# A change to a kernel

A Trainium2 kernel in Tile. Each change is traced through the code before it is run; then its result is given, and at the end why.

## The inputs

From the reference program:

~~~python
D_MODEL = 1024
BATCH = 1
SEQ = 1024
DEPTH = 1
HEAD_DIM = 64
FOX_HEADS = 8
NSA_HEADS = 8
NSA_KV_GROUPS = 2
NSA_REP = NSA_HEADS // NSA_KV_GROUPS
CMP_BLOCK = 32
CMP_STRIDE = 16
CMP_HIDDEN = 256
SLC_BLOCK = 64
SLC_TOPK = 16
WINDOW = 512
Q_BLOCK = 128
REL_BUCKETS = 32
REL_MAX_DIST = 128
D_FF = 4 * D_MODEL
RMS_EPS = 1e-6
NEG_INF = -1e30
FORCED_SCORE = 1e4
SCALE = HEAD_DIM ** -0.5
FOX_W = FOX_HEADS * HEAD_DIM
NSA_W = NSA_HEADS * HEAD_DIM
KV_W = NSA_KV_GROUPS * HEAD_DIM
IN_SPLITS = (FOX_W, FOX_W, FOX_W, FOX_HEADS,
             NSA_W, KV_W, KV_W, KV_W, KV_W, KV_W, KV_W, 3 * NSA_HEADS,
             D_MODEL, D_MODEL)
IN_WIDTH = sum(IN_SPLITS)
kernel_name = "hybrid_fox_nsa_gated_block"
_drawn_inputs = setup_inputs
def setup_inputs(seed: int = 0) -> dict:
    key = jax.random.key(seed)
    ks = jax.random.split(key, 20)
    def w(k, shape, fan_in):
        return jax.random.normal(k, shape, jnp.float32) * fan_in ** -0.5
    def gain(k, shape):
        return 1.0 + 0.05 * jax.random.normal(k, shape, jnp.float32)
    nrm = lambda k, shape: jax.random.normal(k, shape, jnp.float32)
    L = DEPTH
    return {
        "x": nrm(ks[0], (BATCH, SEQ, D_MODEL)),
        "rel_bias_table": 0.5 * nrm(ks[1], (REL_BUCKETS, NSA_HEADS)),
        "g_attn": gain(ks[2], (L, D_MODEL)),
        "w_in": w(ks[3], (L, D_MODEL, IN_WIDTH), D_MODEL),
        "b_forget": 3.0 + 0.5 * nrm(ks[4], (L, FOX_HEADS)),
        "cmp_pe_k": 0.5 * nrm(ks[5], (L, CMP_BLOCK, HEAD_DIM)),
        "cmp_w1_k": w(ks[6], (L, CMP_BLOCK * HEAD_DIM, CMP_HIDDEN), CMP_BLOCK * HEAD_DIM),
        "cmp_w2_k": w(ks[7], (L, CMP_HIDDEN, HEAD_DIM), CMP_HIDDEN),
        "cmp_pe_v": 0.5 * nrm(ks[8], (L, CMP_BLOCK, HEAD_DIM)),
        "cmp_w1_v": w(ks[9], (L, CMP_BLOCK * HEAD_DIM, CMP_HIDDEN), CMP_BLOCK * HEAD_DIM),
        "cmp_w2_v": w(ks[10], (L, CMP_HIDDEN, HEAD_DIM), CMP_HIDDEN),
        "w_br_fox": w(ks[11], (L, FOX_W, D_MODEL), FOX_W),
        "w_br_nsa": w(ks[12], (L, NSA_W, D_MODEL), NSA_W),
        "w_out": w(ks[13], (L, D_MODEL, D_MODEL), D_MODEL),
        "g_mlp": gain(ks[14], (L, D_MODEL)),
        "w_ff1": w(ks[15], (L, D_MODEL, D_FF), D_MODEL),
        "w_ff2": w(ks[16], (L, D_FF, D_MODEL), D_FF),
        "g_final": gain(ks[17], (D_MODEL,)),
    }
def setup_inputs(seed=0):
    import zlib
    import numpy as np
    out = dict(_drawn_inputs(seed))
    spreads = {}
    factors = {'g_attn': 3.498, 'cmp_pe_k': 7.772}
    for name, (base, spread) in spreads.items():
        noise = np.random.default_rng([zlib.crc32(name.encode()), seed]).standard_normal(out[name].shape)
        drawn = base * np.exp(spread * noise) if base else spread * noise
        out[name] = __import__('jax').numpy.asarray(drawn.astype(out[name].dtype))
    for name, factor in factors.items():
        out[name] = (out[name] * factor).astype(out[name].dtype)
    return out
~~~

## The kernel

This version passes the check below. Parts that the changes do not touch are left out, as marked.

~~~python
import math
from contextlib import ExitStack, nullcontext
import numpy as np
import concourse.bass as bass
import concourse.tile as tile
from concourse import mybir
from concourse.masks import make_identity
F32 = mybir.dt.float32
FR = mybir.dt.float32r
BF = mybir.dt.bfloat16
AF = mybir.ActivationFunctionType
OP = mybir.AluOpType
PSUM = bass.MemoryType.PSUM
DRAM = bass.MemoryType.DRAM
P = 128
T = 1024
D = 1024
NT = 8
H = 512
HD = 64
NH = 8
# ... lines 22 to 24 left out
CPAD = 64
# ... lines 26 to 47 left out
def ap(t, off, dims):
    return bass.AP(tensor=t.tensor, offset=t.offset + off, ap=dims)
class Steps:
    def __init__(self):
        self.steps, self.late, self.ws = [], [], []
    def add(self, cost, fn, w=None):
        if w is not None:
            self.ws.append((len(self.steps), w))
        self.steps.append((cost, fn))
        if cost:
            for e in self.late:
                e[0] -= cost
            while self.late and self.late[0][0] <= 0:
                _, c, f, w = self.late.pop(0)
                self.add(c, f, w)
    def after(self, wait, cost, fn, w=None):
        if self.late:
            wait = max(wait, self.late[-1][0])
        self.late.append([wait, cost, fn, w])
# ... lines 67 to 75 left out
    out, i, j, ca, cb = [], 0, 0, 0, 0
# ... lines 77 to 87 left out
    for _, f in steps:
        f()
MM = 216.0
TR = 108.0
class Kernel:
# ... lines 93 to 96 left out
    def pools(self):
        tc, ctx = self.tc, self.ctx
        self.cp = ctx.enter_context(tc.tile_pool(name="const", bufs=1))
        self.small = ctx.enter_context(tc.tile_pool(name="small", bufs=2))
        self.dp = ctx.enter_context(tc.tile_pool(name="dram", bufs=1, space=DRAM))
        self.ps = ctx.enter_context(tc.tile_pool(name="ps", bufs=1, space=PSUM))
        self.wp = ctx.enter_context(tc.tile_pool(name="wp", bufs=2))
        self.big = ctx.enter_context(tc.tile_pool(name="big", bufs=4))
        self.accs = self.ps.tile([P, H], F32, tag="A", bufs=1, name="accs")
        self.an = 0
    def psS(self, name):
        return self.ps.tile([P, H], F32, tag="S", bufs=3, name=name)
    def psT(self, name):
        return self.ps.tile([P, H], F32, tag="T", bufs=2, name=name)
    def psA(self, name):
        self.an ^= 1
        return self.accs[:, self.an * 256:self.an * 256 + 256]
    def psP(self, name):
        return self.ps.tile([P, H], F32, tag="Pj", bufs=2, name=name)
    def mm(self, *a, **k):
        self.last = self.nc.tensor.matmul(*a, **k)
    def tr(self, *a, **k):
        self.last = self.nc.tensor.transpose(*a, **k)
    def wadd(self, parts, name, shape=(8, P), pool=None, gates=False, now=False):
        self.wq.append((parts, name, shape, pool, gates))
        if now:
            self.place(len(self.wq) - 1)
        return len(self.wq) - 1
# ... lines 125 to 130 left out
        for _, w in sorted(st.ws):
# ... lines 132 to 160 left out
    RAW, SPL = 2, 3
    early = {}
    wcap = 3
    VT, VTN = 2, 3
    def wget(self, w):
        n = self.wpos[w]
        self.wload(n + 1)
        self.wsplit(n)
        self.wload(n + self.RAW)
        self.wsplit(n + 1)
        self.wload(n + 1 + self.RAW)
        return self.wdone[n]
# ... lines 173 to 194 left out
        rows = tmp.tile([32, P], F32, tag="ot", bufs=3, name="rows")
        nc.sync.dma_start(rows[0:16], a["cmp_pe_k"].rearrange("l (t s) d -> (l t) (s d)", s=2))
        nc.sync.dma_start(rows[16:32], a["cmp_pe_v"].rearrange("l (t s) d -> (l t) (s d)", s=2))
        pt = self.psA("rowsT")
# ... lines 199 to 223 left out
        return self.big.tile([P, 8, H], dtype, tag="big", name=name)
# ... lines 225 to 229 left out
    def turn_tile(self, y, half, j, name, psf=None):
        nc = self.nc
        hi, lo = self.hT[half]
# ... lines 233 to 241 left out
    def proj(self, st, n, half, name, done, psf=None, parts=1):
        nc = self.nc
        box = {}
# ... lines 245 to 261 left out
    def proj_half(self, st, n, half, name, done, psf=None):
# ... lines 263 to 269 left out
        one = self.small.tile([P, 1], F32, tag="ss", name="warm")
# ... lines 271 to 283 left out
        for _ in range(self.WARM):
# ... lines 285 to 287 left out
        gb = fp.tile([P, T], F32, tag="cb", bufs=1, name="g_attn_b")
# ... lines 289 to 291 left out
        self.wgate = self.wp.tile([P, 8, P], FR, tag="wh", bufs=self.SPL, name="wh_g")
# ... lines 293 to 327 left out
        q0, q1 = split(qs[0], self.AT0), split(qs[1], self.AT1_)
# ... lines 329 to 343 left out
        box = {}
# ... lines 345 to 366 left out
                self.gate = cp.tile([P, NT, 24], F32, name="gate")
# ... lines 368 to 402 left out
            on = self.att.tile([8, T], F32, tag="cb", bufs=1, name="on")
# ... lines 404 to 416 left out
        first = lambda: self.tc.high_priority(offset=self.PRIO)
# ... lines 418 to 425 left out
        for half in range(2):
# ... lines 427 to 435 left out
        pt = self.psA("rel")
# ... lines 437 to 441 left out
        self.farb = self.cp.tile([P, NH], F32, name="farb")
# ... lines 443 to 453 left out
        self.w_d = self.dp.tile([8, 32, 768], F32, name="w_d")
# ... lines 455 to 462 left out
        self.y_d = self.dp.tile([8, 16, 128], F32, name="y_d")
        nc.sync.dma_start(self.y_d, y)
    def q_pair(self, st, c0, name, out, bufs, psf=None):
        nc = self.nc
        n = self.wadd([(None, self.wcols(c0))], name)
        def done(half, ps):
            if half == 0:
                out["q"] = [self.att.tile([P, T], FR, tag="Q", bufs=bufs, name=f"Q{name}_{j}") for j in range(2)]
            c = slice(half * H, half * H + H)
            for j, q in enumerate(out["q"]):
                own = slice(64 * j, 64 * j + 64)
                oth = slice(64 - 64 * j, 128 - 64 * j)
                nc.scalar.activation(q[own, c], ps[own], AF.Copy, scale=-SCALE)
                nc.vector.scalar_tensor_tensor(q[oth, c], ps[own], -SCALE, q[own, c].bitcast(F32),
                                               OP.mult, OP.subtract)
        for half in range(2):
            self.proj_half(st, n, half, name, lambda ps, half=half: done(half, ps), psf)
    def k_pair(self, st, parts, name, alloc, late=None):
        nc = self.nc
        n = self.wadd(parts, name)
        box = {}
        def done(half, ps):
            if half == 0:
                box["k"] = alloc()
            c = slice(half * H, half * H + H)
            for j, (kk, ll) in enumerate(box["k"]):
                own = slice(64 * j, 64 * j + 64)
                oth = slice(64 - 64 * j, 128 - 64 * j)
                nc.scalar.copy(kk[own, c], ps[own])
                nc.scalar.copy(kk[oth, c], ps[own])
                nc.vector.tensor_sub(ll[own, c], ps[own], kk[own, c].bitcast(F32))
                nc.gpsimd.tensor_scalar(ll[oth, c], ll[own, c].bitcast(F32), 1.0, 1.0, op0=OP.mult, op1=OP.mult)
        for half in range(2):
# ... lines 496 to 502 left out
    def v_pair(self, st, parts, name, out, bufs, psf=None, pool=None):
        nc = self.nc
        n = self.wadd(parts, name, pool=pool)
        box = {}
        def done(half, ps):
            if half == 0:
                out["v"] = self.att.tile([P, NT, 2, P], FR, tag="V", bufs=bufs, name=f"V{name}")
            vt = self.att.tile([P, H], F32, tag="vt", bufs=self.VT, name=f"vt{name}{half}")
            nc.scalar.copy(vt, ps)
            box[half] = vt
# ... lines 513 to 521 left out
        for half in range(2):
# ... lines 523 to 527 left out
    def compress(self, st, c0, w1, w2, pecol, name, last):
        nc = self.nc
        n = self.wadd([(None, self.wcols(c0))], name)
        ns = [self.wadd([(None, w1[r * 512:r * 512 + 512, :].rearrange("(t p) j -> p t j", p=P))],
                        f"w1{name}{r}", shape=(4, 256)) for r in range(4)]
        box = {}
        def done(half, ps):
            if half == 0:
                box["eb"] = self.att.tile([P, 2, T], F32, tag="K", bufs=4, name=f"e_{name}")
                box["e"] = box["eb"][:, 0].rearrange("p (g m) -> p g m", g=2)
            pv = ps.rearrange("p (m s) -> p m s", s=2)
            for g in range(2):
                for s in range(2):
                    nc.scalar.copy(box["e"][64 * s:64 * s + 64, g, half * 256:half * 256 + 256],
                                   pv[64 * g:64 * g + 64, :, s])
# ... lines 543 to 585 left out
        for half in range(2):
            self.proj_half(st, n, half, name, lambda ps, half=half: done(half, ps))
        s1 = st[-1]
        s1.after(0, 0, lambda: blocks(0))
        for r in range(4):
            s1.after(s1.wait() + self.CW[0], 12 * 110, lambda r=r: mats(r), ns[r])
        s1.after(s1.wait() + self.CW[1], 2 * TR, turn)
        s1.after(s1.wait() + self.CW[1], 8 * 60, lambda: last(*box["hw"]))
# ... lines 594 to 596 left out
        self.vcmp = cp.tile([P, 2, P], FR, name="vcmp")
# ... lines 598 to 628 left out
        def done(half, ps):
            s = self.att.tile([P, H], F32, tag="vt", bufs=self.VT, name=f"sg{c0}_{f}{half}")
            nc.scalar.activation(s, ps, AF.Tanh, scale=0.5)
            nc.gpsimd.tensor_scalar(s, s, 0.5, 0.5, op0=OP.mult, op1=OP.add)
            nc.sync.dma_start(dst[f * P:(f + 1) * P, half * H:(half + 1) * H], s)
        for half in range(2):
# ... lines 635 to 644 left out
    def scores(self, steps, qf, kf, i, off, spans, name, done, diag=False):
# ... lines 646 to 672 left out
    def softmax(self, p, nm, name, gate=None):
        nc, sp = self.nc, self.small
        den = sp.tile([P, 1], F32, tag="den", bufs=8, name=f"den{name}")
        nc.scalar.activation(p, p, AF.Exp, bias=nm, scale=-1.0, accum_out=den)
        r = sp.tile([P, 1], F32, tag="rd", bufs=8, name=f"rd{name}")
        nc.vector.reciprocal(r, den)
        nc.gpsimd.tensor_scalar(p, p, r, 1.0 if gate is None else gate, op0=OP.mult, op1=OP.mult)
    def turn(self, blocks, dst, name, fold=None):
        nc = self.nc
        pt = self.psT(f"pt{name}")
# ... lines 683 to 685 left out
        th, tl = dst
        if fold is not None:
            up, dn = th[0:HD, fold], th[HD:P, fold]
# ... lines 689 to 693 left out
            src, th, tl = pt[:, rest], th[:, rest], tl[:, rest]
        else:
            src = pt[:, 0:n]
        if len(th.shape) == 3:
# ... lines 698 to 716 stand in the diff
    def row_tile(self, g, name):
# ... lines 718 to 724 stand in the diff
        state = {"first": True}
        def turn(c):
            blocks, alloc, uses, *fold = chunks[c]
            tiles = alloc()
            b = blocks()
            self.turn(b, tiles[0], f"{acc_name}_{c}", *fold)
# ... lines 731 to 745 stand in the diff
        for c in range(nch + 2):
            if c < nch:
                steps.append((4 * TR, lambda c=c: turn(c)))
            if c >= 2:
                steps.append((4 * 109, lambda c=c: mats(c - 2)))
        return steps
    def fox_unit(self, h, g, qf, kf, vf):
        nc = self.nc
        j = h % 2
        rows, s1 = {}, []
        def load_bias():
            if g == self.gorder[0]:
                self.cb = self.att.tile([P, T], F32, tag="cb", bufs=1, name=f"cb{h}")
# ... lines 759 to 761 left out
        for x, i in enumerate((2 * g, 2 * g + 1)):
            n = P * (i + 1)
            nm = f"f{h}_{i}"
            def dst(x=x, nm=nm):
# ... lines 766 to 772 left out
        chunks = []
        a = 2 * g
        def pt():
            th, tl = self.pt_tile(f"f{h}_{g}")
            return (th, tl), th, tl
        def dg():
            dh, dl = self.diag[self.dn % len(self.diag)]
            self.dn += 1
            return (dh[:, P:H], dl[:, P:H]), dh, dl
        for t in range(0, a, 2):
            chunks.append((lambda t=t: [blk(0, t), blk(1, t), blk(0, t + 1), blk(1, t + 1)], pt,
                           lambda b, t=t: [(v(t), b[1][:, 0:256], b[2][:, 0:256], 256),
                                           (v(t + 1), b[1][:, 256:512], b[2][:, 256:512], 256)]))
        chunks.append((lambda: [blk(1, a + 1), blk(0, a), blk(1, a)], dg,
# ... lines 787 to 793 stand in the diff
        for d in range(n):
            t = pool.tile([P, 2, H], FR, tag=f"diag{d}", bufs=1, name=f"diag{len(zs)}{d}")
            for z in zs:
                for x in range(2):
# ... lines 798 to 900 stand in the diff
        for c, _ in feed:
            cum.append(cum[-1] + c)
        start = [0.0]
        for u in units:
            start.append(start[-1] + sum(c for c, _ in u[0]) + sum(c for c, _ in u[1]))
        marks = [(start[v], u[2]) for v, u in enumerate(units)] + [(start[-1], len(feed))]
        self.fed, self.att_ns, self.owed = 0, 0.0, 0.0
        bounds = sorted([(max(t - self.DM * (k < len(feed)), 0.0), 0, cum[k]) for t, k in marks] +
                        [(start[min(u, len(units))], 1, cum[k]) for k, u in holds])
        def rate():
            done, lo, hi = cum[self.fed], 0.0, 1e9
            for t, kind, c in bounds:
                slope = (c - done) / max(t - self.att_ns, 500.0)
                if kind == 0 and c > done:
                    if slope > hi:
                        return hi
                    lo = max(lo, slope)
                elif kind == 1 and c >= done and t > self.att_ns:
                    if slope < lo:
                        return lo
                    hi = min(hi, slope)
            return lo
        def free():
            return self.fed < min([len(feed)] + [k for k, u in holds if self.unit < u])
        trail = []
        def one():
            self.owed -= cum[self.fed + 1] - cum[self.fed]
            self.fed += 1
            while len(trail) > 1 and trail[1][0] <= self.att_ns - self.SLACK:
                trail.pop(0)
            if trail and trail[0][0] <= self.att_ns - self.SLACK:
                with self.tc.issue_after(trail[0][1]):
                    feed[self.fed - 1][1]()
            else:
                feed[self.fed - 1][1]()
        def emit(steps):
            for c, f in steps:
                with self.tc.high_priority(offset=self.PRIO):
                    f()
                self.att_ns += c
                if c:
                    trail.append((self.att_ns, self.last.ins))
                self.owed += c * rate()
                while free() and self.owed >= 0.5 * (cum[self.fed + 1] - cum[self.fed]):
                    one()
        prev, mark = [], 0.0
        for self.unit, (s1, s2, k) in enumerate(units + [([], [], len(feed))]):
            while self.fed < k:
# ... lines 949 to 951 left out
            while prev and free() and self.att_ns + cum[self.fed] - mark < (self.LAT if self.unit > 1 else self.LAT1):
                one()
            both = interleave(s1, prev, self.LEAD)
            at = max([i for i, x in enumerate(both) if any(x is y for y in s1)], default=-1) + 1
            emit(both[:at])
            mark = self.att_ns + cum[self.fed]
            emit(both[at:])
            prev = s2
    LAT1 = 8000.0
    LEAD = 1.5
    PRIO = 1000
    SLACK = 5000.0
    def attention(self):
        nc, tc, a = self.nc, self.tc, self.a
        self.of_d = self.dp.tile([512, T], F32, name="of_d")
        self.on_d = self.dp.tile([512, T], F32, name="on_d")
        self.ga_d = self.dp.tile([D, T], F32, name="ga_d")
        self.gb_d = self.dp.tile([D, T], F32, name="gb_d")
        def fox_qkv(st, p):
# ... lines 971 to 975 left out
            psf = self.psS if len(st) == 4 else None
# ... lines 977 to 984 left out
        pairs = [fox_qkv(qs4, 0)]
        for st in qs4:
            self.commit(st)
        gl = [(O_GA, f, self.ga_d) for f in range(8)] + [(O_GB, f, self.gb_d) for f in range(8)]
        dl, holds = [0], []
# ... lines 990 to 997 left out
        f0, f2, kvs, qs = Steps(), Steps(), [{}, {}], []
        two = lambda g, c0, c1: [(slice(0, HD), self.wcols(c0 + g * HD, HD)),
                                 (slice(HD, P), self.wcols(c1 + g * HD, HD))]
        def nsa_k(st, g, late=None):
            out = kvs[g]
            def alloc():
                kst = self.att.tile([P, 2, CPAD + T], FR, tag="KS", bufs=1, name=f"ks{g}")
# ... lines 1005 to 1014 left out
        def nsa_q(st, p):
            out = {}
            self.q_pair((st,), O_NQ + p * P, f"nq{p}", out, 4, None if p else self.psS)
            qs.append(out)
        nsa_k(f0, 0)
        nsa_q(f0, 0)
        nsa_v(f0, 0)
# ... lines 1022 to 1044 stand in the diff
        while gl:
            self.branch_gate((fa, fb), *gl.pop(0))
        f2.flush()
        base = len(f2.steps)
        f2.ws += [(base + i, w) for i, w in fa.ws]
        f2.steps += fa.steps
        f2.add(0, self.load_of)
# ... lines 1052 to 1066 stand in the diff
            self.att = fp
            self.phase_a([st.steps for st in qs4])
            self.make_diag(fp, 1, (0,))
            with tc.issue_after(self.turned[1]), tc.issue_after(self.last.ins):
# ... lines 1071 to 1079 left out
            units = []
            for h in range(NH):
                o, j = pairs[h // 2], h % 2
                for g in self.gorder:
                    units.append((*self.fox_unit(h, g, lambda o=o, j=j: o["q"][j], lambda o=o, j=j: o["k"][j],
                                                 lambda o=o: o["v"]), dl[h // 2]))
# ... lines 1086 to 1104 stand in the diff
                tail += f2.steps[k][0]
            self.attend(units, f2.steps[:k], holds2, {self.ON3: lambda: self.load_on((3,))})
            run(f2.steps[k:])
    NGATE = 6
    DM = 8000.0
# ... lines 1110 to 1126 stand in the diff
        self.load_o(self.on, self.on_d, js, "on")
    def branch(self, st, wa, stage, name, of, done, wide=False):
        nc = self.nc
        for f2 in range(4):
            n = self.wadd([(None, wa[:, f2 * 256:f2 * 256 + 256].rearrange("(k p) c -> p k c", p=P))],
                          f"br{name}{f2}", shape=(4, 256))
            for fx in range(2):
                for half in range(2):
                    f = 2 * f2 + fx
                    box = {}
                    def part(i, f=f, fx=fx, half=half, n=n, box=box):
                        hi, lo = self.wget(n)
                        if i == 0:
                            box["sg"] = stage(f, half)
                            psf = self.psS if wide and (2 * f + half) % 5 > 1 else self.psP
                            box["ps"] = psf(f"br{name}{f}{half}")
                        o = of()[half]
                        mm = [(w, k + d) for ks in ((0, 1, 2), (3,)) for w, d in ((lo, 0), (hi, 4), (hi, 0))
                              for k in ks]
                        for m in range(6 * i, 6 * i + 6):
                            w, k = mm[m]
                            self.mm(box["ps"], w[:, k % 4, fx * P:(fx + 1) * P], o[:, k],
                                             start=m == 0, stop=m == 11)
                        if i == 1:
                            done(f, half, box["ps"], box["sg"])
                    for i in range(2):
                        st.add(6 * MM, lambda i=i, part=part: part(i), n)
    def branch_fox(self, st):
        nc = self.nc
        def done(f, half, ps, sg):
            nc.vector.tensor_mul(sg, ps, sg)
            nc.sync.dma_start(self.ga_d[f * P:(f + 1) * P, half * H:(half + 1) * H], sg)
        box = {}
        def stage(f, half):
            if f < self.FST:
                sg = self.att.tile([P, H], F32, tag="vt", bufs=self.VT, name=f"msf{f}{half}")
            else:
                if not box:
                    box["t"] = self.att.tile([P, 4, H], F32, tag="V", bufs=2, name="msf")
                sg = box["t"][:, 2 * (f % 2) + half]
            nc.sync.dma_start(sg, self.ga_d[f * P:(f + 1) * P, half * H:(half + 1) * H])
            return sg
        self.branch(st, self.a["w_br_fox"], stage, "f", lambda: self.of, done)
    def load_of(self):
        self.of = [self.big_tile(f"of{half}") for half in range(2)]
        self.load_o(self.of, self.of_d, range(4), "of")
    def merge(self):
# ... lines 1174 to 1178 left out
        xp = self.o4 = self.ctx.enter_context(tc.tile_pool(name="o4", bufs=8))
        box = {}
        mrg = [None, None]
        st = Steps()
        def done(f, half, ps, sg):
            sg, pf = sg
            nc.vector.tensor_mul(sg, ps, sg)
            nc.vector.tensor_add(sg, sg, pf)
            if mrg[half] is None:
                mrg[half] = (hx_tile(f"mh{half}") if half else self.big_tile("mh0"), hx_tile(f"ml{half}"))
            th, tl = (t[:, f] for t in mrg[half])
            nc.scalar.copy(th, sg)
            nc.vector.tensor_sub(tl, sg, th.bitcast(F32))
        def stage(f, half):
            if f < 2:
                if not box:
                    box["t"] = self.big_tile("msn", F32)
                c = 4 * f + 2 * half
                t = box["t"][:, c:c + 2]
            else:
                t = xp.tile([P, 2, H], F32, tag="o", name=f"msn{f}{half}")
            for x, d in enumerate((self.gb_d, self.ga_d)):
                nc.sync.dma_start(t[:, x], d[f * P:(f + 1) * P, half * H:(half + 1) * H])
            return t[:, 0], t[:, 1]
# ... lines 1203 to 1205 left out
        for r, blocks in enumerate(self.WO):
# ... lines 1207 to 1240 left out
            def part(n, i):
                u, ch = blocks[n]
                mine = [x for x in range(8) if blocks[x][1] == ch]
                first, last = n == mine[0], n == mine[-1]
                if first:
                    wide = (i < 2, ch == 1, ch == 0)[r]
                    acc[ch, i] = (self.psS if wide else self.psP)(f"wo{r}{ch}{i}")
                th, j = divmod(i, 4)
                wpart(acc[ch, i], mrg[th], wo[r, u, ch], 2 * u, slice(j * P, j * P + P), first, last)
                if last:
                    x1_done(i, ch, acc[ch, i])
# ... lines 1252 to 1265 left out
        def dest(key, j, alloc, whole=False):
# ... lines 1267 to 1325 left out
        done, self.defer = self.defer, None
# ... lines 1327 to 1332 left out
    WO = ([(u, ch) for ch in range(2) for u in range(4)],
# ... lines 1334 to 1339 left out
    LEADU = 4
# ... lines 1341 to 1370 left out
        hi = self.wp.tile([P, n, P], FR, tag="wh", bufs=self.SPL, name=f"w1h{u}{g}")
        lo = self.wp.tile([P, n, P], FR, tag="wl", bufs=self.SPL, name=f"w1l{u}{g}")
# ... lines 1373 to 1379 left out
            p, q = (self.wp.tile([P, 8, P], F32, tag="wr", bufs=self.RAW, name=f"ss{x}_{u}") for x in range(2))
# ... lines 1381 to 1424 left out
        def act(c, src=None):
            nc.scalar.activation(c, c if src is None else src, AF.Relu)
            nc.scalar.activation(c, c, AF.Square)
        def add(n, bank):
            self.added = nc.vector.tensor_add(U[n], U[bank], U[n]).ins
            act(U[n])
# ... lines 1431 to 1447 left out
            add_to("s1", nc.vector.tensor_add, "h21", "h22")
            add_to("s2", nc.vector.tensor_sub, "s1", "h11")
# ... lines 1450 to 1455 left out
        order = [(u, i) for u in range(self.LEADU) for i in range(2, 7)]
# ... lines 1457 to 1471 left out
    G = 4
# ... lines 1473 to 1477 left out
        W, ops, banks, box = {}, {}, {}, {"n": 0}
# ... lines 1479 to 1531 left out
        one = [self.psS, self.psS, self.psS, self.psX]
        two = [self.psT, self.psT, self.psP, self.psP]
# ... lines 1534 to 1595 left out
            x = self.wp.tile([P, D], F32, tag=tag, bufs=self.RAW if tag == "wr" else self.SPL, name=f"x2_{i}")
# ... lines 1597 to 1639 left out
def host_arrays(inputs):
    arrays = {}
    for name in _INS:
        a = np.ascontiguousarray(inputs[name])
        if name in _ONE_LAYER:
            a = a.reshape(a.shape[1:])
        arrays[name] = a
    arrays["onehot"] = bucket_onehot()
    return arrays
# ... lines 1649 to 1655 stand in the diff
        aps[name] = nc.dram_tensor(f"in_{name}_dram", a.shape, mybir.dt.from_np(a.dtype),
                                   kind="ExternalInput").ap()
    out = nc.dram_tensor("out_0_dram", (T, D), F32, kind="ExternalOutput").ap()
    with tile.TileContext(nc, schedule_with_timeline_sim=True) as tc:
# ... lines 1660 to 1662 left out
~~~

## The check

Each version is built for the chip and then run in the instruction-level simulator with its race detector on. The run must end, and the outputs must be finite and agree with the reference within bounds. A version can fail by a data race, a semaphore race, a deadlock, NaN or inf, wrong values, a read of memory that it has not written, or a refusal by the build. The simulator fills memory that was never written with NaN and refuses most reads of bytes that still belong to an earlier tile. Tile gives a tile its slot at its first write; tiles of one tag take their slots in the order in which the code first writes them, while other ready work may be reordered; a deadlock over slots is found when the kernel is built.

## Change 1, to the kernel above

~~~diff
--- before.py
+++ after.py
@@ -698,19 +698,22 @@
             src = src.rearrange("p (a b) -> p a b", b=th.shape[2])
         nc.scalar.copy(th, src)
         nc.vector.tensor_sub(tl, src, th.bitcast(F32))
-    def finish(self, pa, dst, j, q0, name):
-        nc = self.nc
-        own = slice(64 * j, 64 * j + 64)
-        oth = slice(64 - 64 * j, 128 - 64 * j)
+    def finish(self, pa, js, dst, q0, name):
+        nc = self.nc
         t = self.att.tile([P, 256], F32, tag="ot", bufs=3, name=f"ot{name}")
-        nc.scalar.copy(t[own], pa[oth])
-        nc.vector.tensor_add(t[own], pa[own], t[own])
+        for n, j in enumerate(js):
+            own = slice(64 * j, 64 * j + 64)
+            oth = slice(64 - 64 * j, 128 - 64 * j)
+            c = slice(256 * n, 256 * n + 256)
+            nc.scalar.copy(t[own], pa[oth, c])
+            nc.vector.tensor_add(t[own], pa[own, c], t[own])
+        rows = slice(64 * js[0], 64 * js[-1] + 64)
         if dst is not None:
-            nc.sync.dma_start(dst[:, q0:q0 + 256], t[own])
+            nc.sync.dma_start(dst[:, q0:q0 + 256], t[rows])
             return
         on, c = self.on[q0 // H], slice(q0 % H, q0 % H + 256)
-        nc.scalar.copy(on[own, 3, c], t[own])
-        nc.vector.tensor_sub(on[own, 7, c], t[own], on[own, 3, c].bitcast(F32))
+        nc.scalar.copy(on[rows, 3, c], t[rows])
+        nc.vector.tensor_sub(on[rows, 7, c], t[rows], on[rows, 3, c].bitcast(F32))
     def pt_tile(self, name):
         t = self.att.tile([P, 2, H], FR, tag="PT", bufs=3, name=f"PT{name}")
         return t[:, 0], t[:, 1]
@@ -718,7 +721,7 @@
         if g < 2:
             return self.att.tile([P, H], F32, tag="P0", bufs=2, name=name)
         return self.att.tile([P, T], F32, tag="P1", bufs=2, name=name)
-    def pv(self, chunks, acc_name, done):
+    def pv(self, chunks, acc_name, done, whole=False):
         nc = self.nc
         box = {}
         nch = len(chunks)
@@ -731,15 +734,16 @@
             box[c] = tiles
         def mats(c):
             if state["first"]:
-                box["acc"] = self.psA("acc" + acc_name)
+                box["acc"] = self.accs if whole else self.psA("acc" + acc_name)
             us = chunks[c][2](box[c])
             acc = box["acc"]
             for x, (w, th, tl, n) in enumerate(us):
                 end = c == nch - 1 and x == len(us) - 1
+                o = n(acc) if callable(n) else acc[:, 0:n]
                 if tl is not None:
-                    self.mm(acc[:, 0:n], w, tl, start=state["first"], stop=False)
+                    self.mm(o, w, tl, start=state["first"], stop=False)
                     state["first"] = False
-                self.mm(acc[:, 0:n], w, th, start=False, stop=end)
+                self.mm(o, w, th, start=False, stop=end)
             if c == nch - 1:
                 done(acc)
         steps = []
@@ -787,7 +791,7 @@
                        lambda b: [(v(a + 1), b[1][:, 0:256], b[2][:, 0:256], 256),
                                   (v(a), b[1][:, 256:512], b[2][:, 256:512], 256)]))
         dst = self.of_d[h * HD:(h + 1) * HD, :]
-        s2 = self.pv(chunks, f"f{h}_{g}", lambda acc: self.finish(acc, dst, j, g * 256, f"f{h}_{g}"))
+        s2 = self.pv(chunks, f"f{h}_{g}", lambda acc: self.finish(acc, (j,), dst, g * 256, f"f{h}_{g}"))
         return s1, s2
     def make_diag(self, pool, n, zs):
         self.diag, self.dn = [], 0
@@ -798,103 +802,98 @@
                     self.nc.gpsimd.tensor_scalar(t[:, x, z * P:(z + 1) * P], self.zero, 1.0, 1.0,
                                                  op0=OP.mult, op1=OP.mult)
             self.diag.append((t[:, 0], t[:, 1]))
-    def nsa_unit(self, h, g, qf, ksf, kwf, vf):
-        nc = self.nc
-        j, g_ = h % 2, h // 4
+    def nsa_unit(self, p, g, qf, ksf, kwf, vf):
+        nc = self.nc
+        g_ = p // 2
         rows, s1 = {}, []
+        a, b = 2 * g, 2 * g + 1
         def load_bias():
-            if g == self.order(h)[0]:
-                self.ww = self.att.tile([P, 640], F32, tag="ww", bufs=2, name=f"ww{h}")
-                for x in range(4):
-                    nc.sync.dma_start(self.ww[32 * x:32 * x + 32],
-                                      ap(self.w_d, h * 32 * 768 + 127 - 32 * x, [[767, 32], [1, 640]]))
-            rows["ww"] = self.ww
+            if g == self.order(p)[0]:
+                self.wc = self.att.tile([P, 2, 120], F32, tag="wcmp", bufs=2, name=f"wcmp{p}")
+                for x in range(8):
+                    nc.sync.dma_start(self.wc[16 * x:16 * x + 16],
+                                      ap(self.y_d, p * 4096 + 7 - x, [[128, 16], [2048, 2], [1, 120]]))
+                self.ww = []
+                for j in range(2):
+                    w = self.att.tile([P, 640], F32, tag="ww", bufs=3, name=f"ww{2 * p + j}")
+                    for x in range(4):
+                        nc.sync.dma_start(w[32 * x:32 * x + 32],
+                                          ap(self.w_d, (2 * p + j) * 32 * 768 + 127 - 32 * x, [[767, 32], [1, 640]]))
+                    self.ww.append(w)
+            rows["ww"], rows["wc"] = self.ww, self.wc
+        def row(kind, j, x, w, tag, nm):
+            if (kind, j, x) not in rows:
+                rows[kind, j, x] = self.att.tile([P, w], F32, tag=tag, bufs=2, name=nm)
+            return rows[kind, j, x]
         s1.append((0, load_bias))
-        a, b = 2 * g, 2 * g + 1
-        for x, i in enumerate((a, b)):
-            n = P * (i + 1)
-            nm = f"n{h}_{i}"
-            gt = lambda br, i=i: self.gate[:, i, 3 * h + br:3 * h + br + 1]
-            t0 = max(0, i - 4)
-            nw = P * (i + 1 - t0)
-            def dp(x=x, nm=nm):
-                if ("p", x) not in rows:
-                    rows["p", x] = self.row_tile(g, "p" + nm)
-                return rows["p", x]
-            def dw(x=x, nm=nm):
-                if ("w", x) not in rows:
-                    rows["w", x] = (self.att.tile([P, CPAD + 512], F32, tag="W0", bufs=2, name="w" + nm) if g < 2
-                                    else self.att.tile([P, CPAD + 640], F32, tag="W1", bufs=2, name="w" + nm))
-                return rows["w", x]
-            near = max(0, n - 2 * P)
-            spans = [(0, CPAD, "c", lambda i=i: self.wcmp[:, h, 56 - 8 * i:56 - 8 * i + CPAD],
-                      lambda dw=dw: dw()[:, 0:CPAD])]
-            if near:
-                spans.append((CPAD, CPAD + near, "s",
-                              lambda near=near: self.farb[:, h:h + 1].to_broadcast([P, near]), dp))
-            spans.append((CPAD + near, CPAD + n, "s", lambda n=n, near=near: rows["ww"][:, 640 - (n - near):640],
-                          lambda dp=dp, near=near: dp()[:, near:]))
-            def slc_done(m, x=x, n=n, nm=nm, gt=gt):
-                self.softmax(rows["w", x][:, 0:CPAD], m["c"], nm + "c", gt(0))
-                self.softmax(rows["p", x][:, 0:n], m["s"], nm + "s", gt(1))
-            self.scores(s1, qf, ksf, i, 0, spans, nm, slc_done)
-            self.scores(s1, qf, kwf, i, t0 * P,
-                        [(0, nw, "w", lambda nw=nw: rows["ww"][:, 640 - nw:640], lambda dw=dw: dw()[:, CPAD:])],
-                        nm + "w",
-                        lambda m, x=x, nw=nw, nm=nm, gt=gt: self.softmax(rows["w", x][:, CPAD:CPAD + nw], m["w"],
-                                                                         nm + "w", gt(2)))
-        sb = lambda x, t: rows["p", x][:, t * P:(t + 1) * P]
-        def wb(x, t):
+        for j in range(2):
+            h = 2 * p + j
+            for x, i in enumerate((a, b)):
+                n = P * (i + 1)
+                nm = f"n{h}_{i}"
+                gt = lambda br, i=i, h=h: self.gate[:, i, 3 * h + br:3 * h + br + 1]
+                t0 = max(0, i - 4)
+                nw = P * (i + 1 - t0)
+                big = g > 1
+                pw = P * ((3, 4), (7, 8))[big][x]
+                ww_ = CPAD + P * ((3, 4), (5, 5))[big][x]
+                dp = lambda j=j, x=x, pw=pw, nm=nm, big=big: row("p", j, x, pw, f"P{int(big)}{x}", "p" + nm)
+                dw = lambda j=j, x=x, w=ww_, nm=nm, big=big: row("w", j, x, w, f"W{int(big)}{0 if big else x}", "w" + nm)
+                near = max(0, n - 2 * P)
+                spans = [(0, CPAD, "c", lambda i=i, j=j: rows["wc"][:, j, 56 - 8 * i:56 - 8 * i + CPAD],
+                          lambda dw=dw: dw()[:, 0:CPAD])]
+                if near:
+                    spans.append((CPAD, CPAD + near, "s",
+                                  lambda near=near, h=h: self.farb[:, h:h + 1].to_broadcast([P, near]), dp))
+                spans.append((CPAD + near, CPAD + n, "s",
+                              lambda n=n, near=near, j=j: rows["ww"][j][:, 640 - (n - near):640],
+                              lambda dp=dp, near=near: dp()[:, near:]))
+                def slc_done(m, j=j, x=x, n=n, nm=nm, gt=gt):
+                    self.softmax(rows["w", j, x][:, 0:CPAD], m["c"], nm + "c", gt(0))
+                    self.softmax(rows["p", j, x][:, 0:n], m["s"], nm + "s", gt(1))
+                q = lambda j=j: qf(j)
+                self.scores(s1, q, ksf, i, 0, spans, nm, slc_done)
+                self.scores(s1, q, kwf, i, t0 * P,
+                            [(0, nw, "w", lambda nw=nw, j=j: rows["ww"][j][:, 640 - nw:640],
+                              lambda dw=dw: dw()[:, CPAD:])], nm + "w",
+                            lambda m, j=j, x=x, nw=nw, nm=nm, gt=gt: self.softmax(
+                                rows["w", j, x][:, CPAD:CPAD + nw], m["w"], nm + "w", gt(2)))
+        sb = lambda j, x, t: rows["p", j, x][:, t * P:(t + 1) * P]
+        def wb(j, x, t):
             t0 = max(0, a + x - 4)
-            return rows["w", x][:, CPAD + (t - t0) * P:CPAD + (t - t0 + 1) * P]
-        cb = lambda x: rows["w", x][:, 0:P]
+            return rows["w", j, x][:, CPAD + (t - t0) * P:CPAD + (t - t0 + 1) * P]
+        cb = lambda j, x: rows["w", j, x][:, 0:P]
         vs = lambda t: vf()[:, t, 0, :]
         vw = lambda t: vf()[:, t, 1, :]
-        pairs = [(lambda t=t: vs(t), lambda t=t: [sb(0, t), sb(1, t)]) for t in range(0, a + 1)]
-        pairs += [(lambda t=t: vw(t), lambda t=t: [wb(0, t), wb(1, t)]) for t in range(max(0, a - 3), a + 1)]
-        pairs += [(lambda: self.vcmp[:, g_, :], lambda: [cb(0), cb(1)])]
-        single = a >= 4
+        four = [(0, 0), (0, 1), (1, 0), (1, 1)]
+        of = lambda x: (lambda acc: acc.rearrange("p (j x q) -> p j x q", j=2, x=2)[:, :, x])
+        two = lambda t: t.rearrange("p (j q) -> p j q", j=2)
+        def pt(nb):
+            th, tl = self.pt_tile(f"n{p}_{g}")
+            return (th[:, 0:nb], tl[:, 0:nb]), th, tl
         chunks = []
-        def pt(nb):
-            th, tl = self.pt_tile(f"n{h}_{g}")
-            return (th[:, 0:nb], tl[:, 0:nb]), th, tl
-        def dg():
-            dh, dl = self.diag[self.dn % len(self.diag)]
-            self.dn += 1
-            dv = lambda t: t.rearrange("p (a b) -> p a b", b=P)[:, 1::2, :]
-            return (dv(dh), dv(dl)), dh, dl
-        x = 0
-        while x < len(pairs) or single:
-            two = pairs[x:x + 2]
-            x += len(two)
-            one = len(two) < 2 and single
-            if one:
-                single = False
-            nb = len(two) * 256 + (P if one else 0)
-            fold = slice(256 * len(two) - 256, 256 * len(two)) if x == len(pairs) and two else None
-            def blocks(two=two, one=one):
-                r = [y for t in two for y in t[1]()]
-                return r + ([wb(0, a - 4)] if one else [])
-            def uses(bx, two=two, one=one, fold=fold):
-                r = []
-                for y, t in enumerate(two):
-                    c = slice(256 * y, 256 * y + 256)
-                    r.append((t[0](), bx[1][:, c], None if c == fold else bx[2][:, c], 256))
-                if one:
-                    c = slice(256 * len(two), 256 * len(two) + P)
-                    r.append((vw(a - 4), bx[1][:, c], bx[2][:, c], P))
-                return r
-            chunks.append((blocks, lambda nb=nb: pt(nb), uses, fold))
-        chunks.append((lambda: [sb(1, b), wb(1, b)], dg,
-                       lambda bx: [(vs(b), bx[1][:, 0:256], bx[2][:, 0:256], 256),
-                                   (vw(b), bx[1][:, 256:512], bx[2][:, 256:512], 256)]))
-        dst = self.on_d[h * HD:(h + 1) * HD, :] if h < NH - 1 else None
-        s2 = self.pv(chunks, f"n{h}_{g}", lambda acc: self.finish(acc, dst, j, g * 256, f"n{h}_{g}"))
+        for t in range(a + 1):
+            chunks.append((lambda t=t: [sb(j, x, t) for j, x in four], lambda: pt(H),
+                           lambda bx, t=t: [(vs(t), bx[1], bx[2], H)]))
+        for t in range(max(0, a - 3), a + 1):
+            chunks.append((lambda t=t: [wb(j, x, t) for j, x in four], lambda: pt(H),
+                           lambda bx, t=t: [(vw(t), bx[1], bx[2], H)]))
+        chunks.append((lambda: [cb(j, x) for j, x in four], lambda: pt(H),
+                       lambda bx: [(self.vcmp[:, g_, :], bx[1], None, H)], slice(0, H)))
+        if a >= 4:
+            chunks.append((lambda: [wb(j, 0, a - 4) for j in range(2)], lambda: pt(256),
+                           lambda bx: [(vw(a - 4), two(bx[1][:, 0:256]), two(bx[2][:, 0:256]), of(0))]))
+        chunks.append((lambda: [sb(0, 1, b), sb(1, 1, b), wb(0, 1, b), wb(1, 1, b)], lambda: pt(H),
+                       lambda bx: [(vs(b), two(bx[1][:, 0:256]), two(bx[2][:, 0:256]), of(1)),
+                                   (vw(b), two(bx[1][:, 256:H]), two(bx[2][:, 256:H]), of(1))]))
+        dst = None if (p, g) in self.KEEP else self.on_d[p * P:(p + 1) * P, :]
+        s2 = self.pv(chunks, f"n{p}_{g}", lambda acc: self.finish(acc, (0, 1), dst, g * 256, f"n{p}_{g}"), True)
         return s1, s2
+    KEEP = (3, 2), (3, 1)
     gorder = (3, 0, 2, 1)
     gorder4 = (0, 3, 2, 1)
-    def order(self, h):
-        return self.gorder4 if h == 4 else self.gorder
+    def order(self, p):
+        return self.gorder4 if p == 2 else self.gorder
     LAT = 2000.0
     def attend(self, units, feed, holds=(), calls={}):
         cum = [0.0]
@@ -1022,23 +1021,22 @@
         self.commit(f0)
         nsa_q(f2, 1)
         f2.flush()
-        due, holds2 = [0] * 8 + [len(f2.steps)] * 8, []
+        due, holds2 = [0] * 4 + [len(f2.steps)] * 4, []
         while len(gl) > self.NGATE:
             self.branch_gate((f2,), *gl.pop(0))
         nsa_v(f2, 1)
         nsa_q(f2, 2)
         f2.flush()
         late = []
-        holds2.append((len(f2.steps), 15))
+        holds2.append((len(f2.steps), 7))
         nsa_k(f2, 1, late)
         f2.flush()
         for g in self.gorder4:
             due.append(late[g > 1])
-        due += [late[1]] * 4
-        holds2.append((late[0] - 1, 16))
+        holds2.append((late[0] - 1, 8))
         nsa_q(f2, 3)
         f2.flush()
-        due += [len(f2.steps)] * 8
+        due += [len(f2.steps)] * 4
         while len(gl) > 2:
             self.branch_gate((f2,), *gl.pop(0))
         fa, fb = Steps(), Steps()
@@ -1052,15 +1050,15 @@
         base = len(f2.steps)
         f2.ws += [(base + i, w) for i, w in fb.ws]
         f2.steps += fb.steps
-        holds2.append((len(f2.steps), 17))
+        holds2.append((len(f2.steps), 9))
         f2.add(0, lambda: self.load_on((0, 1)))
-        due[28] = len(f2.steps)
+        due[14] = len(f2.steps)
         base = len(f2.steps)
         self.branch_fox(f2)
         at = base + self.ON2
         f2.ws = [(i + (i >= at), w) for i, w in f2.ws]
         f2.steps.insert(at, (0, lambda: self.load_on((2,))))
-        holds2.append((at, 25))
+        holds2.append((at, 13))
         self.commit(f2)
         self.commit(f2)
         with tc.tile_pool(name="fox", bufs=2) as fp:
@@ -1086,19 +1084,13 @@
             self.attend(units, f1.steps, holds)
         with tc.tile_pool(name="nsa", bufs=2) as np_:
             self.att, self.VT = np_, self.VTN
-            self.make_diag(np_, 1, (0, 2))
-            self.wcmp = np_.tile([P, NH, 120], F32, tag="wcmp", bufs=1, name="wcmp")
-            for x in range(8):
-                nc.sync.dma_start(self.wcmp[16 * x:16 * x + 16],
-                                  ap(self.y_d, 7 - x, [[128, 16], [2048, NH], [1, 120]]))
             run(f0.steps)
             units = []
-            for h in range(NH):
-                o, j, kv = qs[h // 2], h % 2, kvs[h // 4]
-                for g in self.order(h):
-                    units.append((*self.nsa_unit(h, g, lambda o=o, j=j: o["q"][j], lambda kv=kv: kv["ks"],
-                                                 lambda kv=kv: kv["kw"], lambda kv=kv: kv["v"]),
-                                  due[4 * h + self.order(h).index(g)]))
+            for p in range(NH // 2):
+                o, kv = qs[p], kvs[p // 2]
+                for g in self.order(p):
+                    units.append((*self.nsa_unit(p, g, lambda j, o=o: o["q"][j], lambda kv=kv: kv["ks"],
+                                                 lambda kv=kv: kv["kw"], lambda kv=kv: kv["v"]), due[len(units)]))
             tail, k = 0.0, len(f2.steps)
             while tail < self.LEAVE:
                 k -= 1
@@ -1110,17 +1102,19 @@
     CW = 3000, 2000
     LEAVE = 7000.0
     ON2 = 24
-    ON3 = 31
+    ON3 = 15
     FST = 6
     def load_o(self, tiles, src, js, name):
         nc = self.nc
         for j in js:
-            r = slice(0, HD if name == "on" and j == 3 else P)
             for half, t in enumerate(tiles):
+                c = slice(0, H)
+                if name == "on" and j == 3:
+                    c = (slice(0, 256), slice(256, H))[half]
                 raw = self.att.tile([P, H], F32, tag="vt", bufs=self.VT, name=f"or{name}{half}{j}")
-                nc.sync.dma_start(raw[r], src[j * P:j * P + r.stop, half * H:(half + 1) * H])
-                nc.scalar.copy(t[r, j], raw[r])
-                nc.gpsimd.tensor_sub(t[r, 4 + j], raw[r], t[r, j].bitcast(F32))
+                nc.sync.dma_start(raw[:, c], src[j * P:(j + 1) * P, half * H + c.start:half * H + c.stop])
+                nc.scalar.copy(t[:, j, c], raw[:, c])
+                nc.gpsimd.tensor_sub(t[:, 4 + j, c], raw[:, c], t[:, j, c].bitcast(F32))
     def load_on(self, js):
         if 0 in js:
             self.on = [self.big_tile(f"on{half}") for half in range(2)]
@@ -1649,7 +1643,7 @@
 def kernel(**inputs):
     import concourse.bacc as _bacc
     from concourse.bass_utils import run_bass_kernel_spmd as _run
-    nc = _bacc.Bacc("TRN2", target_bir_lowering=False, num_devices=1)
+    nc = _bacc.Bacc("TRN2", target_bir_lowering=False, num_devices=1, dynamic_dma_scratch_size=256)
     arrays, aps = {}, {}
     for name, a in host_arrays(inputs).items():
         arrays[f"in_{name}_dram"] = a
~~~

### Trace

1. The diff, hunk by hunk.
   - `finish`: takes `js`, one 256-column part of `pa` per head, one store over `rows`.
   - `pv`: `whole` takes all of `self.accs` (one PSUM bank); `n` may be a callable that views the accumulator.
   - `fox_unit`: passes `(j,)`.
   - `nsa_unit`: one unit per head pair. Tags `wcmp` (2 bufs), `ww` (3), rows `P00 P01 P10 P11`, `W00 W01 W10` (2 bufs each), `PT` in place of `diag`.
   - `KEEP`, `order(p)`: (3,2) and (3,1) write `self.on` directly.
   - `due`, `holds2`, `ON3`: halved unit numbers.
   - The nsa pool: `make_diag` and the one `wcmp` tile go; 16 units.
   - `load_o`: j=3 loads half the columns on all rows.
   - `Bacc`: `dynamic_dma_scratch_size=256`.

2. `finish`. For js=(0,1), n=0 gives t[0:64] = pa[64:128, 0:256] + pa[0:64, 0:256]. n=1 gives t[64:128] = pa[0:64, 256:512] + pa[64:128, 256:512]. `rows` is 0:128 and dst is `on_d[p*P:(p+1)*P]`, also 128 rows. For fox js=(j,), c is 0:256 and `rows` is 64 rows, matching `of_d`. Each add has one PSUM input, within the rule of the Trainium skill's PSUM page. Closed.

3. Does the accumulator start correctly? The first use is always t=0 with n=H, so `start=True` writes all 512 columns. The PSUM page says this clears the bits of the whole bank in the written quadrants and overwrites. Later strided writes use `start=False` on columns whose bits are set. Columns are (j, x, q). `four` is (0,0),(0,1),(1,0),(1,1), so head j holds 256j to 256j+255, as `finish` expects. `of(1)` is [P,2,128] at columns 128 and 384, and the moving view is [P,2,128]. It stays inside one bank. Closed.

4. Coverage of keys at g=3 (a=6, b=7). Selected: t=0..6 for all four, then t=7 for x=1. Window: t=3..6 for all, t=2 for x=0 through `wb(j, 0, a-4)`, and t=7 for x=1. At g=0: t=0 selected, t=0 window, compressed, then t=1 for x=1. The sets are right. The fold of (0,H) meets left-out lines in `turn`. The old code already folded a whole block there at a=0 (3 pairs, last chunk nb=256, fold 0:256), so an empty rest was a handled case. The exact lines are not shown.

5. Widths. P rows: x=0 needs 128·3=384 at i=2 and 896 at i=6, given 384 and 896. x=1 needs 512 and 1024, given the same. W rows: 64+384 at i=2, 64+512 at i=3, 64+640 for big units. `cb` reads columns 0:128; 0:64 comes from span "c", 64:128 from the window span. `wcmp` at i=0 reads 56:120 of 120. The `y_d` offset is p·4096 = 2p·2048. All fit.

6. Slots of the rows. How many tiles of each tag live together?
   `rows[kind, j, x] = self.att.tile([P, w], F32, tag=tag, bufs=2, name=nm)`.
   P10 gets (j0,x0) and (j1,x0): two. P11, P00, P01, W00 and W01 likewise get two per unit. For W in a big unit the tag is `f"W{int(big)}{0 if big else x}"`, which is W10 for x=0 and for x=1. So W10 gets four tiles per big unit: (0,0), (0,1), (1,0), (1,1), over two slots.

7. Can the third W10 tile get a slot in unit 0? Its g is 3 (`gorder = (3, 0, 2, 1)`), so it is big.
   - The scores of h=0, x=0 write W10 tile 1, and x=1 writes tile 2. Both slots are taken.
   - The scores of h=1, x=0 first write tile 3 through the "c" span. It needs tile 1 or tile 2 released.
   - Tile 1 is still to be read by this unit's own s2: window chunks t=3..6, the compressed chunk and the a-4 chunk. Its release depends on all six; tile 2 is read by the same window chunks t=3..6, by the compressed chunk and by the last chunk.

8. Could the scheduler run those reads ahead of the blocked write? Each of those chunks also reads head 1: `[wb(j, x, t) for j, x in four]`, `[cb(j, x) for j, x in four]`, `[wb(j, 0, a - 4) for j in range(2)]`. A chunk's transposes share one `psT` tile, of which there are two. That tile is free only after the copies that follow all its blocks, and those include head 1's block from tile 3 or 4. Six chunks read tile 1 and only two T tiles exist, so the transposes of tile 1 cannot all run before tile 3 is written. Moreover the seven selected chunks come first on tag T. Each holds `sb(1, 0, t)`, whose softmax comes in `slc_done` after that of the blocked "c" span, so the first write of its `den` tile must follow that one's in tag order.
   The cycle: write of tile 3 → release of tile 1 or tile 2 → T slots for its chunks → head 1's rows → write of tile 3. No other unit's work breaks it. Reordering does not help.

9. Was this cycle absent before? The old unit held one head: two W1 tiles, two slots, and s2 read only them. The count of four is new, and no larger `bufs` is passed anywhere.

10. Space, as the scratch argument changes too. Rows before: 2·(2048+4096+2304+2816)=22528 bytes. After: 2·(1536+2048+3584+4096+1792+2304+2816)=36352. Growth is 13824. `ww` adds 2560, `wcmp` goes 3840 to 1920, and `diag` drops 4096. The net is +10368. The SBUF page puts the descriptor scratch at 16 KiB; if the argument is bytes, 16128 are given back. The full total cannot be formed, but no refusal over space is shown. The printed DMAs issue from `nc.sync`, which need no SWDGE ring.

11. Unit numbers. `due` has 4+4+4+4=16 entries. `load_on((0,1))` is held to 9, and unit 7's `finish` is emitted in unit 8. `load_on((2,))` is held to 13, and unit 11's `finish` falls in 12. The KS writes are held to 8, after unit 7's scores. ON3=15 loads columns 0:256 and 768:1024, from units 13 and 12, whose finishes are emitted by unit 14. `due[14]` makes `self.on` exist before unit 14's `finish`. All consistent.

12. Weighing. Arithmetic, column maps, holds and DRAM ranges close. The W10 tag asks for four simultaneously live tiles from two slots in the first nsa unit, whatever the schedule. The expected failure is a slot deadlock found at build; a refusal over space is only a remote alternative.

Verdict before the run: it deadlocks (chance of passing: 4 in 100).

### Result

The version deadlocked.

~~~text
DeadlockException: Deadlock detected!
Tile ks1_6914 (needed by I-6916, InstTensorScalarPtr from kernel.py::1006) is waiting for a slot of tag 'KS' of pool 'nsa' (bufs=1); all of that tag's slots are held by ks0_4049.
Tile ww3_5514 (needed by I-5515, InstDMACopy from kernel.py::820) is waiting for a slot of tag 'ww' of pool 'nsa' (bufs=3); all of that tag's slots are held by ww0_4244, ww1_4249, ww2_5509.
Tile wcmp2_6926 (needed by I-6927, InstDMACopy from kernel.py::814) is waiting for a slot of tag 'wcmp' of pool 'nsa' (bufs=2); all of that tag's slots are held by wcmp0_4235, wcmp1_5500.
Tile ptn0_3_2_4570 (needed by I-4571, InstMatmult from kernel.py::119) is waiting for a slot of tag 'T' of pool 'ps' (bufs=2); all of that tag's slots are held by ptn0_3_0_4554, ptn0_3_1_4562.
Tile wn1_6_4368 (needed by I-4369, InstCustomDveAnt from kernel.py::665) is waiting for a slot of tag 'W10' of pool 'nsa' (bufs=2); all of that tag's slots are held by wn0_6_4258, wn0_7_4314.
Tile sn1_6w_1_4409 (needed by I-4410, InstMatmult from kernel.py::117) is waiting for a slot of tag 'S' of pool 'ps' (bufs=3); all of that tag's slots are held by sn1_6_0_4364, sn1_6_1_4377, sn1_6w_0_4404.
Tile wh_g2848_5_5000 (needed by I-5002, InstTensorCopy from kernel.py::158) is waiting for a slot of tag 'wh' of pool 'wp' (bufs=3); all of that tag's slots are held by wh_g2848_2_4263, wh_g2848_3_4494, wh_g2848_4_4788.
Tile wr_g2848_7_5004 (needed by I-5005, InstDMACopy from kernel.py::140) is waiting for a slot of tag 'wr' of pool 'wp' (bufs=2); all of that tag's slots are held by wr_g2848_5_4498, wr_g2848_6_4792.
If the tiles on a line above must be live at the same time, raise bufs= for their tag or give some of them another tag.
  line 1653, in kernel: with tile.TileContext(nc, schedule_with_timeline_sim=True) as tc:
~~~

## Trying a fix

Steps 6 to 8 found this fault. The message confirms it: `wn1_6_4368` waits for `W10` (bufs=2), held by `wn0_6_4258` and `wn0_7_4314`, while `ptn0_3_2_4570` waits for `T`. Four slots are needed; naming the tag by `x` supplies two pairs.

~~~diff
--- before.py
+++ after.py
@@ -839,5 +839,5 @@
                 ww_ = CPAD + P * ((3, 4), (5, 5))[big][x]
                 dp = lambda j=j, x=x, pw=pw, nm=nm, big=big: row("p", j, x, pw, f"P{int(big)}{x}", "p" + nm)
-                dw = lambda j=j, x=x, w=ww_, nm=nm, big=big: row("w", j, x, w, f"W{int(big)}{0 if big else x}", "w" + nm)
+                dw = lambda j=j, x=x, w=ww_, nm=nm, big=big: row("w", j, x, w, f"W{int(big)}{x}", "w" + nm)
                 near = max(0, n - 2 * P)
                 spans = [(0, CPAD, "c", lambda i=i, j=j: rows["wc"][:, j, 56 - 8 * i:56 - 8 * i + CPAD],
~~~

W10 and W11 each get one tile per head in a big unit, so two slots suffice, as for the other row tags. The second tag adds 2 times 2816, or 5632 bytes per partition. With step 10's 10368 the growth is 16000, just under the 16128 that the smaller scratch should return. The risks are the unseen space total and the whole-bank accumulator meeting left-out users of `psA`; a pass is likely. Chance of passing: 83 in 100.

The patched version passed the check.

The patch cures the fault: the build ends and the whole check passes, though the patched version was not run on a chip. It adds no order and keeps the two-head unit; it gives up 5632 bytes per partition. The build accepts the space, but neither the full total nor the bytes that the smaller scratch returns is shown. No printed line shows the same slip elsewhere. The smaller scratch was not run alone.

## Why change 1 failed

The rule behind the message: tiles of one tag share its `bufs` slots, and a slot is freed only after the tile's last read or write. If each tile that holds a slot has even one reader that waits, directly or through other tiles, on the tile that needs the slot, no order of the work helps. Before the change a unit covered one head, so its `W1` tag with `bufs=2` held just two tiles.

On a chip. The build stops while the instructions are being ordered, so no program exists and nothing reaches a chip.

The trace in hindsight. The forecast was right, and steps 6 to 8 decided it. The recount agrees: rows 22528 and 36352 bytes, net +10368, six chunks that read the first W10 tile, 16 `due` entries. The doubt over space is settled for the build, though the total is not shown: the patched version takes 5632 bytes more and still builds. Its pass also bears out, in the simulator, the whole-chunk fold and the accumulator views. Step 4 rested on left-out lines of `turn`, step 8 partly on those of `scores` and `turn`, and step 11 partly on left-out lines of the feed.

To carry over. When a work unit is widened, as here from one head to two, evaluate each tag string for every index and count the tiles first written before any is released. If the count exceeds `bufs`, check whether any reader that must finish before a slot is freed needs, directly or through other tiles, the tile that waits.
